# A change to a kernel

A Trainium2 kernel in raw Bass. Each change is traced through the code before it is run; then its result is given, and at the end why.

## The inputs

From the reference program:

~~~python
D_MODEL = 1024
BATCH = 1
SEQ = 512
DEPTH = 2
DEC_BATCH = 8
DEC_SEQ = 1
PAST_LEN = 4096
PAGE_SIZE = 128
N_MIXERS = 2
N_RET_LAYERS = (DEPTH + N_MIXERS - 1) // N_MIXERS
N_GDN_LAYERS = DEPTH // N_MIXERS
RET_HEADS = 4
RET_DK = D_MODEL // RET_HEADS
RET_DV = 2 * RET_DK
RET_IN = 2 * RET_HEADS * RET_DK + 2 * RET_HEADS * RET_DV
RET_CHUNK = 64
ROPE_BASE = 10000.0
GDN_HEADS = 8
GDN_DK = 128
GDN_DV = 128
GDN_QKV = GDN_HEADS * (2 * GDN_DK + GDN_DV)
GDN_IN = GDN_QKV + GDN_HEADS * GDN_DV + 2 * GDN_HEADS
CONV_W = 4
GDN_CHUNK = 64
D_FF = 2816
EPS = 1e-6
kernel_name = 'retention_gdn_macaron_decode_step'
_drawn_inputs = setup_inputs
def setup_inputs(seed: int = 0) -> dict:
    key = jax.random.key(seed)
    ks = jax.random.split(key, 17)
    f32 = jnp.float32
    def nrm(k, shape, scale):
        return jax.random.normal(k, shape, f32) * scale
    x_prompt = nrm(ks[0], (BATCH, SEQ, D_MODEL), 1.0)
    x_sample = nrm(ks[1], (DEC_BATCH, DEC_SEQ, D_MODEL), 1.0)
    state_ret = nrm(ks[2], (N_RET_LAYERS, DEC_BATCH, RET_HEADS, RET_DK, RET_DV), 1.0)
    state_gdn = nrm(ks[3], (N_GDN_LAYERS, DEC_BATCH, GDN_HEADS, GDN_DK, GDN_DV), 0.5)
    state_gdn_conv = nrm(ks[4], (N_GDN_LAYERS, DEC_BATCH, CONV_W - 1, GDN_QKV), 1.0)
    norm_g = 1.0 + nrm(ks[5], (DEPTH, 3, D_MODEL), 0.05)
    ffn_gu = nrm(ks[6], (DEPTH, 2, D_MODEL, 2 * D_FF), D_MODEL ** -0.5)
    ffn_down = nrm(ks[7], (DEPTH, 2, D_FF, D_MODEL), D_FF ** -0.5)
    ret_w_in = nrm(ks[8], (N_RET_LAYERS, D_MODEL, RET_IN), D_MODEL ** -0.5)
    ret_w_out = nrm(ks[9], (N_RET_LAYERS, RET_HEADS * RET_DV, D_MODEL), (RET_HEADS * RET_DV) ** -0.5)
    gdn_w_in = nrm(ks[10], (N_GDN_LAYERS, D_MODEL, GDN_IN), D_MODEL ** -0.5)
    gdn_conv_w = nrm(ks[11], (N_GDN_LAYERS, CONV_W, GDN_QKV), CONV_W ** -0.5)
    gdn_a_log = jnp.log(jax.random.uniform(ks[12], (N_GDN_LAYERS, GDN_HEADS), f32, 1.0, 16.0))
    dt = jnp.exp(jax.random.uniform(ks[13], (N_GDN_LAYERS, GDN_HEADS), f32, math.log(1e-3), math.log(1e-1)))
    gdn_dt_bias = dt + jnp.log(-jnp.expm1(-dt))
    gdn_norm_w = 1.0 + nrm(ks[14], (N_GDN_LAYERS, GDN_DV), 0.05)
    gdn_w_out = nrm(ks[15], (N_GDN_LAYERS, GDN_HEADS * GDN_DV, D_MODEL), (GDN_HEADS * GDN_DV) ** -0.5)
    final_g = 1.0 + nrm(ks[16], (D_MODEL,), 0.05)
    return {'x_prompt': x_prompt, 'x_sample': x_sample, 'state_ret': state_ret, 'state_gdn': state_gdn,
            'state_gdn_conv': state_gdn_conv, 'norm_g': norm_g, 'ffn_gu': ffn_gu, 'ffn_down': ffn_down,
            'ret_w_in': ret_w_in, 'ret_w_out': ret_w_out, 'gdn_w_in': gdn_w_in, 'gdn_conv_w': gdn_conv_w,
            'gdn_a_log': gdn_a_log, 'gdn_dt_bias': gdn_dt_bias, 'gdn_norm_w': gdn_norm_w,
            'gdn_w_out': gdn_w_out, 'final_g': final_g}
def setup_inputs(seed=0):
    import zlib
    import numpy as np
    out = dict(_drawn_inputs(seed))
    spreads = {}
    factors = {'gdn_norm_w': 2.707}
    for name, (base, spread) in spreads.items():
        noise = np.random.default_rng([zlib.crc32(name.encode()), seed]).standard_normal(out[name].shape)
        drawn = base * np.exp(spread * noise) if base else spread * noise
        out[name] = __import__('jax').numpy.asarray(drawn.astype(out[name].dtype))
    for name, factor in factors.items():
        out[name] = (out[name] * factor).astype(out[name].dtype)
    return out
~~~

## The kernel

This version passes the check below. Parts that the changes do not touch are left out, as marked.

~~~python
from contextlib import ExitStack
import concourse.bass as bass
from concourse import mybir
F32 = mybir.dt.float32
F32R = mybir.dt.float32r
ALU = mybir.AluOpType
ACT = mybir.ActivationFunctionType
P = 128
D, SEQ, DEC = 1024, 512, 8
KT = D // P
NTOK = SEQ + DEC
HALF = NTOK // 2
# ... lines 13 to 16 left out
RH, RK, RV = 4, 256, 512
RET_SCALE = RK ** -0.5
RING = 4
class Steps:
    def __init__(self, names):
        self.names, self.seen = names.split(), 0
    def __call__(self, name, turn):
        return turn * len(self.names) + self.names.index(name) + 1
    def did(self, name):
        assert self.names[self.seen % len(self.names)] == name, (name, self.names[self.seen % len(self.names)])
        self.seen += 1
# ... lines 28 to 37 stand in the diff
GH, GG, GC, LV = 8, 4, 4, 6
GDN_SLOTS, GDN_UNITS = 10, 24
GDN_SLOT_DONE = [0, 2, 4, 6, 8, 10, 12, 14, 16, 20, 24]
CONV, TAPS = 3 * D, 4
# ... lines 42 to 46 left out
def pairs(before, level, late, samples=None, early={}):
    out = []
    for p in range(2):
        both = (2 * p, 2 * p + 1)
        for group in before:
            out += [f"{n}.{c}" for c in both for n in group.split()]
        for l in range(1, LV + 1):
            for group in level:
                for c in both:
                    out += [f"{n}{l}.{c}" for n in group.split() if not (l == LV and n in ("b", "z"))]
                    if group == "a b" and l in early and c % 2 == 0:
                        out += [f"os{GC * p + b}" for b in early[l]]
            if samples and l in samples:
                out += [f"{n}{p}" for n in samples[l][0].split()]
                out += [f"{n}{GC * p + b}" for b in samples[l][1] for n in samples[l][2].split()]
        for group in late:
            out += [f"{n}.{c}" for c in both for n in group.split()]
    return " ".join(out)
def each(n, *names):
    return " ".join(f"{m}{i}" for i in range(n) for m in names)
PRE_T = Steps("cw ba tb bcol blast smp")
PRE_V = Steps("wg cw bf ba y m d di z w p0 p1 p2 p3 p4 p5 p6 l r sp a bcol cdl kd beb sma smb eab")
PRE_A = Steps("e na beta ebc cd kd ea")
# ... lines 70 to 72 left out
GDN_T = Steps(" ".join([
    "ct", " ".join((f"cs{TURN_AFTER[n]} " if n in TURN_AFTER else "") + (f"ln{LENGTH_AFTER[n]} " if n in LENGTH_AFTER else "")
                   + " ".join(f"bc{m}" for m in SPREAD_AFTER.get(n, [])) for n in range(16)),
    pairs(["br kt vt kk", "qk mt"], ["t", "a b"], ["u wk", "w o s"],
          early={3: (0,), 5: (2,)}, samples={1: ("r", (), ""), 2: ("", (0, 1), "wr"), 3: ("", (1,), "os"), 4: ("", (2, 3), "wr"), 5: ("", (3,), "os")}),
# ... lines 78 to 93 stand in the diff
        self.kind, self.slots, self.units, self.cols, self.norm, self.index = kind, slots, units, cols, norm, index
    def slot_done(self, k):
        return self.part0 + self.per_slot * (k - self.slot0 + 1)
    def unit_done(self, u):
# ... lines 98 to 128 left out
def build(nc, a, outs):
    with ExitStack() as ctx:
# ... lines 131 to 141 left out
        ones = sb("ones", [P, P])
        gains = sb("gains", [P, 56])
        gain_rows = sb("gain_rows", [56, P])
        eps = sb("eps", [P, 1])
# ... lines 146 to 148 left out
        ps = ctx.enter_context(nc.psum_tensor("ps", [P, 8, 512], F32))
# ... lines 150 to 156 left out
        parts_done = sem("parts_done")
# ... lines 158 to 178 left out
        ret_t, ret_v, ret_a, ret_p = sem("ret_t"), sem("ret_v"), sem("ret_a"), sem("ret_p")
# ... lines 180 to 185 left out
        gdn_t, gdn_v, gdn_a, gdn_p = sem("gdn_t"), sem("gdn_v"), sem("gdn_a"), sem("gdn_p")
# ... lines 187 to 198 left out
        def every(ap):
            return ap.rearrange("p (o n) -> p o n", o=1).broadcast_to([P, GG, P])
# ... lines 201 to 213 left out
        with ExitStack() as st:
# ... lines 215 to 217 left out
            rg = sb("rg", [P, 4, NTOK], stack=st)
            ro = sb("ro", [P, 4, SEQ], stack=st)
# ... lines 220 to 227 left out
            rinv_o = sb("rinv_o", [P, SEQ], stack=st)
# ... lines 229 to 231 left out
            o_s = sb("o_s", [P, 4, DEC], stack=st)
            osq_s = sb("osq_s", [P, 4, DEC], stack=st)
            rinv_s = sb("rinv_s", [P, DEC], stack=st)
            yh = sb("yh", [P, 4, NTOK], F32R, stack=st)
            with ExitStack() as scores:
                ktok = sb("ktok", [P, 4, RK], stack=scores)
                pt = sb("pt", [P, 1280], stack=scores)
            yl = sb("yl", [P, 4, NTOK], F32R, stack=st)
# ... lines 240 to 290 left out
        ut, negup, biglo = (gcon[:, n * P:(n + 1) * P] for n in range(3))
# ... lines 292 to 372 left out
        def _(pool):
# ... lines 374 to 441 left out
            def gdn_body(ph, g):
                T, V, A, Q = GDN_T, GDN_V, GDN_A, GDN_P
# ... lines 444 to 446 left out
                pool.wait_ge(parts_done, ph.part0 + GDN_UNITS * g)
# ... lines 448 to 453 left out
                pool.wait_ge(gdn_a, A("cse2", g))
# ... lines 455 to 458 left out
                add = lambda o, i0, i1, op: nc.gpsimd.tensor_tensor(o, i0, i1, op)
                for p in range(2):
                    both = [(2 * p + x_, chain[x_]) for x_ in range(2)]
                    for c, ch in both:
# ... lines 463 to 469 stand in the diff
                        add(ch["d1"][:], ch["d1"][:], heads(small[:, 6, c, h0:h0 + GG]), ALU.mult).then_inc(gdn_p, Q.did(f"d1b.{c}"))
                    for c, ch in both:
                        pool.wait_ge(gdn_v, V(f"L.{c}", g))
                        add(ch["la"][:], ch["d1"][:], every(levels[0]), ALU.mult).then_inc(gdn_p, Q.did(f"l0.{c}"))
                    for l in range(1, LV + 1):
                        for c, ch in both:
                            if l == 2:
                                pool.wait_ge(gdn_v, V(f"m0.{c}", g))
                            if l > 2:
                                pool.wait_ge(gdn_t, T(f"t{l - 2}.{c}", g))
                            add(ch["lb" if l % 2 else "la"][:], ch["d1"][:], every(levels[l]), ALU.mult).then_inc(gdn_p, Q.did(f"l{l}.{c}"))
                        if l in (2, 4):
                            for b in range(GC * p + l - 2, GC * p + l):
                                pool.wait_ge(g_landed[b % RING], 32 * g + 16 * p + 16)
                                pool.wait_ge(gdn_t, T(f"r{p}", g))
                                mine = g_ring[:, b % RING]
                                add(mine, mine, heads(eab[:, 0, h0:h0 + GG, b]), ALU.mult).then_inc(gdn_p, Q.did(f"se{b}"))
                    for c, ch in both:
                        pool.wait_ge(gdn_v, V("s0" if c == 0 else f"S.{c - 1}", g))
                        add(gs2[:], gs[:], heads(cdrep[:, c, h0:h0 + GG]), ALU.mult).then_inc(gdn_p, Q.did(f"s2.{c}"))
                    for b in range(GC * p, GC * p + GC):
                        pool.wait_ge(gdn_v, V(f"sn{b}", g))
                        pool.dma_start(state(outs[6], b), g_ring[:, b % RING]).then_inc(g_stored[b % RING], 16)
                    if p == 0:
                        for b in range(RING):
                            pool.wait_ge(g_stored[b], 32 * g + 16)
                            pool.wait_ge(gdn_t, T(f"os{b}", g))
# ... lines 497 to 524 left out
        def _(pe):
# ... lines 526 to 555 left out
            def ret_body(ph, h):
# ... lines 557 to 599 left out
                pe.wait_ge(ret_a, RET_A("v3", h))
                for e in range(4):
                    m_ = nc.tensor.transpose(ps[0:DEC, 7, e * P:(e + 1) * P], rv[:, e, SEQ:NTOK], ident[:])
                m_.then_inc(ret_t, RET_T.did("vs"))
                pe.wait_ge(ret_a, RET_A("vs", h))
                for e in range(4):
# ... lines 606 to 608 left out
                    m_.then_inc(ret_t, RET_T.did(f"o{e}"))
                for t in range(2):
                    pe.wait_ge(ret_a, RET_A(f"sq{t}", h))
# ... lines 612 to 614 left out
                    m_.then_inc(ret_t, RET_T.did(f"s{t}"))
                pe.wait_ge(ret_p, RET_P("sum3", h))
                pe.wait_ge(ret_a, RET_A("sq2", h))
                nc.tensor.matmul(ps[:, 6, :], ones[:], osum[:], start=True, stop=True).then_inc(ret_t, RET_T.did("n"))
                for g in range(4):
                    for b in (2 * g, 2 * g + 1):
                        if b < 2:
                            pe.wait_ge(ret_a, RET_A(f"s{b}", h))
                        else:
                            pe.wait_ge(ret_v, RET_V(f"u{b - 2}", h))
                        nc.tensor.matmul(ps[:, 4 + b % 2, :], sel[:, b, :], vtok_s[:], start=True, stop=True)\
                            .then_inc(ret_t, RET_T.did(f"b{b}"))
# ... lines 627 to 633 stand in the diff
                        pe.wait_ge(ret_v, RET_V(f"u{b}", h))
                        for e in range(4):
                            for t in range(2):
                                m_ = nc.tensor.matmul(ps[:, 7, e * DEC + b:e * DEC + b + 1],
# ... lines 638 to 648 stand in the diff
                        slot(6 + n // 4)
# ... lines 650 to 657 stand in the diff
                    for n, (w_, v) in enumerate(((hi_w, xh), (hi_w, xl), (lo_w, xh))):
                        for h in range(2):
                            m_ = nc.tensor.matmul(ps[:, 2 * q + h, 0:HALF], w_, v[:, t, h * HALF:(h + 1) * HALF],
                                                  start=t == 0 and n == 0, stop=t == KT - 1 and n == 2)
                return m_
# ... lines 663 to 672 left out
            def gdn_pre_after(n):
                if n == 0:
                    pe.wait_ge(pre_v, PRE_V("bf", 0))
                    pe.wait_ge(gdn_a, GDN_A("ctc", 0))
# ... lines 677 to 679 left out
                if n == 4:
# ... lines 681 to 683 left out
                    nc.tensor.matmul(ps[:, 6, 160:192], ones[:], a_tok, start=True, stop=True).then_inc(pre_t, PRE_T.did("blast"))
# ... lines 685 to 688 left out
            def gdn_body(ph, g):
                T, V, A, Q = GDN_T, GDN_V, GDN_A, GDN_P
                h0 = g * GG
                def v(name):
                    pe.wait_ge(gdn_v, V(name, g))
                def act_(name):
                    pe.wait_ge(gdn_a, A(name, g))
                def did(m_, name):
                    m_.then_inc(gdn_t, T.did(name))
# ... lines 698 to 769 left out
                for p in range(2):
                    both = [(2 * p + x_, 4 * x_, chain[x_]) for x_ in range(2)]
# ... lines 772 to 836 left out
                            nc.tensor.matmul(o, gs[:, h, :], ch["eb"][:, h, :], start=True, stop=False)
# ... lines 838 to 908 left out
        def _(act):
# ... lines 910 to 921 left out
            def root_of(m):
                act.wait_ge(ssq_sum, m + 1)
                nc.scalar.activation(halves(rinv[:]), ps[:, 6:8, 0:HALF], ACT.Sqrt, scale=1.0 / D,
                                     bias=eps[:, 0:1]).then_inc(ssq_root, 1)
# ... lines 926 to 930 left out
            def ret_body(ph, h, last):
                def split_next(j):
                    if not (last and j == RET_SLOTS - 1 and not ph.next_cols):
                        cols = ph.next_cols if last and j == RET_SLOTS - 1 else ph.cols
                        split(ph, ph.slot0 + RET_SLOTS * h + j + 1, (j + 1) % 2, cols,
                              ph.part0 + RET_UNITS * h + RET_SLOT_DONE[j])
# ... lines 937 to 941 left out
                for c in range(4):
                    act.wait_ge(ret_t, RET_T(f"v{c}", h))
                    nc.scalar.activation(vtok[:, c, :], ps[:, 4 + c, :], ACT.Copy).then_inc(ret_a, RET_A.did(f"v{c}"))
                act.wait_ge(ret_t, RET_T("vs", h))
                nc.scalar.activation(vtok_s[:], ps[0:DEC, 7, :], ACT.Copy).then_inc(ret_a, RET_A.did("vs"))
                for e in range(4):
                    act.wait_ge(ret_t, RET_T(f"o{e}", h))
                    nc.scalar.activation(ro[:, e, :], ps[:, 4 + e, :], ACT.Copy).then_inc(ret_a, RET_A.did(f"o{e}"))
                    if e >= 2:
                        act.wait_ge(ret_p, RET_P(f"sum{e - 2}", h))
                    nc.scalar.activation(osq[:, e % 2, :], ps[:, 4 + e, :], ACT.Square).then_inc(ret_a, RET_A.did(f"sq{e}"))
                split_next(4)
                if not first:
                    act.wait_ge(s_out_stored, 16 * h)
                for t in range(2):
                    act.wait_ge(ret_t, RET_T(f"s{t}", h))
                    nc.scalar.activation(s_out[:, t, :], ps[:, 4 + t, :], ACT.Copy).then_inc(ret_a, RET_A.did(f"s{t}"))
                act.wait_ge(ret_t, RET_T("n", h))
                nc.scalar.activation(rinv_o[:], ps[:, 6, :], ACT.Sqrt, scale=1.0 / RV, bias=eps[:, 0:1])\
                    .then_inc(ret_a, RET_A.did("root"))
                act.wait_ge(head_landed, 16 * h + 16)
                for g in range(4):
                    for b in (2 * g, 2 * g + 1):
# ... lines 965 to 979 stand in the diff
                    if last:
                        act.wait_ge(acc_free, ph.unit0 + RET_UNITS * h + 12 + n + 1)
                        scaled(ph.norm, n, n % 2, False)
            def gdn_pre_after(n):
                if n == 1:
                    act.wait_ge(pre_v, PRE_V("m", 0))
                    nc.scalar.activation(small[:, 1], small[:, 1], ACT.Exp).then_inc(pre_a, PRE_A.did("e"))
                    nc.scalar.activation(a_log[:], a_log[:], ACT.Exp).then_inc(pre_a, PRE_A.did("na"))
                    nc.scalar.activation(small[:, 6], ba[:, :, 0:GH], ACT.Sigmoid).then_inc(pre_a, PRE_A.did("beta"))
                if n == 5:
                    act.wait_ge(pre_v, PRE_V("kd", 0))
                    nc.scalar.activation(ebcol[:], bcol[:], ACT.Exp).then_inc(pre_a, PRE_A.did("ebc"))
                    nc.scalar.activation(cdrep[:], cdrep[:], ACT.Exp).then_inc(pre_a, PRE_A.did("cd"))
                    nc.scalar.activation(kdcol[:], kdcol[:], ACT.Exp).then_inc(pre_a, PRE_A.did("kd"))
                    nc.scalar.activation(small[:, 4, 4, :], small[:, 5, 4, :], ACT.Exp).then_inc(pre_a, PRE_A.did("ea"))
            def gdn_body(ph, g, last):
                T, V, A, Q = GDN_T, GDN_V, GDN_A, GDN_P
                def split_next(j):
                    cols = ph.next_cols if last and j == GDN_SLOTS - 1 else ph.cols
                    split(ph, ph.slot0 + GDN_SLOTS * g + j + 1, (j + 1) % 2, cols, ph.part0 + GDN_UNITS * g + GDN_SLOT_DONE[j])
                def t_(name):
                    act.wait_ge(gdn_t, T(name, g))
                def v(name):
                    act.wait_ge(gdn_v, V(name, g))
                t_("ct")
                nc.scalar.activation(c_old[:], ps[:, 6, 0:12 * 3 * DEC], ACT.Copy).then_inc(gdn_a, A.did("ctc"))
                for n in range(12):
# ... lines 1007 to 1011 left out
                    nc.scalar.activation(dst[:, n % 4, SEQ:NTOK], cv[:, n % 2, SEQ + 3:C_LEN:TAPS], ACT.Silu).then_inc(gdn_a, A.did(f"si{n}"))
                    if g == 0:
                        gdn_pre_after(n)
                    if n in (4, 8, 11):
# ... lines 1016 to 1019 left out
                        nc.scalar.activation(c_out[:, y_, :], ps[0:TAIL, 7, :], ACT.Copy).then_inc(gdn_a, A.did(f"cse{y_}"))
                    if n < 8:
# ... lines 1022 to 1025 left out
                        act.wait_ge(gdn_a, A(f"si{n}", g))
                        nc.scalar.activation(sq[:, n % 2, :], dst[:, n % 4, :], ACT.Square).then_inc(gdn_a, A.did(f"sq{n}"))
                    if n == 9:
                        t_("ln7")
                        act.wait_ge(eps_set, 6)
                        nc.scalar.activation(halves(roots[:]), ps[0:GH, 4:6, 0:HALF], ACT.Sqrt, scale=scale_q[:, 0:1], bias=eps_q[:, 0:1])\
# ... lines 1032 to 1038 stand in the diff
                        nc.scalar.activation(dst, by_head(bank), f_).then_inc(gdn_a, A.did(name))
                    for c, bb, ch in both:
# ... lines 1041 to 1050 stand in the diff
                    for l in range(1, LV + 1):
                        for c, bb, ch in both:
                            if l < LV:
                                t_(f"mt.{c}" if l == 1 else f"b{l - 1}.{c}")
                                none = levels[LV][:, P // 2:P // 2 + 2 ** l].rearrange("p (o j) -> p o j", o=1)
                                dst = blocks(flat(ch["t1"]), l, 0)
                                nc.scalar.activation(dst, none.broadcast_to([P, dst.shape[1], 2 ** l]), ACT.Copy)\
                                    .then_inc(gdn_a, A.did(f"z{l}.{c}"))
                        for c, bb, ch in both:
                            t_(f"t{l}.{c}")
                            nc.scalar.activation(blocks(flat(ch["t1"]), l, 1), blocks(ps[:, bb + 3, :], l, 1), ACT.Copy).then_inc(gdn_a, A.did(f"t{l}.{c}"))
                    for c, bb, ch in both:
                        t_(f"u.{c}")
                        copy(ch["u"][:], bb + 1, f"u.{c}")
                        t_(f"wk.{c}")
                        copy(ch["wk"][:], bb + 3, f"wk.{c}")
                    for c, bb, ch in both:
                        t_(f"o.{c}")
                        nc.scalar.activation(gq[:, :, c * P:(c + 1) * P], by_head(bb + 1), ACT.Copy).then_inc(gdn_a, A.did(f"oc.{c}"))
                act.wait_ge(acc_free, ph.unit0 + GDN_UNITS * g + 16)
                nc.scalar.activation(gz[:], gz[:], ACT.Silu).then_inc(gdn_a, A.did("sz"))
# ... lines 1072 to 1090 left out
            for ph in phases:
# ... lines 1092 to 1116 left out
                if ph.kind == "down":
                    def body(i, last):
                        for q in range(2):
# ... lines 1120 to 1127 left out
                            nc.scalar.activation(xh[:, t, :], x[:, t, :], ACT.Copy,
                                                 scale=gains[:, bass.ds(KT * ph.norm + t, 1)]).then_inc(x_high, 1)
# ... lines 1130 to 1135 left out
        def _(dve):
            def split(ph, k, s, cols):
                dve.wait_ge(w_high, k + 1)
                nc.vector.tensor_tensor(wl[:, s, 0:cols], raw[:, s, 0:cols], wh[:, s, 0:cols].bitcast(F32),
                                        ALU.subtract).then_inc(w_low, 1)
            def scaled_low(m, t):
                dve.wait_ge(x_high, KT * m + t + 1)
                nc.vector.scalar_tensor_tensor(xl[:, t, :], x[:, t, :], gains[:, bass.ds(KT * m + t, 1)],
                                               xh[:, t, :].bitcast(F32), ALU.mult, ALU.subtract).then_inc(x_low, 1)
            dve.wait_ge(gains_turned, 1)
            nc.vector.tensor_copy(gains[:], ps[:, 7, 0:56]).then_inc(gains_ready, 1)
            dve.wait_ge(gains_ready, 1)
            for t in range(KT):
                b = 2 * (t % 2)
                dve.wait_ge(parts_done, t + 1)
# ... lines 1151 to 1157 stand in the diff
                    if not (last and j == RET_SLOTS - 1 and not ph.next_cols):
                        cols = ph.next_cols if last and j == RET_SLOTS - 1 else ph.cols
                        split(ph, ph.slot0 + RET_SLOTS * h + j + 1, (j + 1) % 2, cols)
                def arrived(j):
                    dve.wait_ge(parts_done, ph.part0 + RET_UNITS * h + j + 1)
# ... lines 1163 to 1165 left out
                V, A, T = RET_V, RET_A, RET_T
                for j, (dst, scale, name) in enumerate(((rq, 1.0, "q"), (rk, RET_SCALE, "k"))):
                    split_next(j)
                    if first and j == 0:
                        dve.wait_ge(ssq_root, ph.norm)
                        nc.vector.reciprocal(rinv[:], rinv[:]).then_inc(ssq_inv, 1)
# ... lines 1172 to 1176 left out
                    if j or not first:
                        dve.wait_ge(ret_v, V("q", h) if j else V("yl", h - 1))
# ... lines 1179 to 1194 left out
                dve.wait_ge(ret_t, T("p0", h))
                nc.vector.tensor_tensor(pt[:, 0:512], ps[:, 4, :], head_c[:, 0:512], ALU.mult).then_inc(ret_v, V.did("pt0"))
                dve.wait_ge(ret_t, T("p1", h))
                nc.vector.tensor_tensor(pt[:, 512:896], ps[:, 5, 0:384], head_c[:, 0:384], ALU.mult).then_inc(ret_v, V.did("pt1"))
                dve.wait_ge(ret_t, T("p23", h))
                nc.vector.tensor_tensor(pt[:, 896:1152], ps[:, 6, 0:256], head_c[:, 0:256], ALU.mult)
                nc.vector.tensor_tensor(pt[:, 1152:1280], ps[:, 6, 256:384], head_c[:, 0:128], ALU.mult).then_inc(ret_v, V.did("pt23"))
                for name, c in (("k01", 0), ("k23", 2)):
                    dve.wait_ge(ret_t, T(name, h))
# ... lines 1204 to 1206 left out
                    m_.then_inc(ret_v, V.did(name))
                split_next(4)
                dve.wait_ge(ret_a, A("root", h))
                nc.vector.reciprocal(rinv_o[:], rinv_o[:]).then_inc(ret_v, V.did("ro"))
                for g in range(4):
                    for b in (2 * g, 2 * g + 1):
                        dve.wait_ge(ret_t, T(f"b{b}", h))
                        dve.wait_ge(ret_a, A(f"g{b}", h))
                        for t in range(2):
                            st_ = s_ring[:, b % RING, t, :]
# ... lines 1217 to 1250 stand in the diff
                    nc.vector.tensor_tensor(xt, pair(n), xt, ALU.add).then_inc(acc_free, 1)
                    if n == 3:
                        split_next(7)
                    if last:
                        scaled_low(ph.norm, n)
# ... lines 1256 to 1259 left out
            def gdn_pre(ph):
                dve.wait_ge(pre_landed, 96)
                own = gains[:, KT * (ph.norm - 1):KT * ph.norm].rearrange("p (t o) -> p t o", o=1)
                pre_did(nc.vector.tensor_tensor(wba[:], wba[:], own.broadcast_to([P, KT, 2 * GH]), ALU.mult), "wg")
# ... lines 1264 to 1266 left out
                nc.vector.reciprocal(rinv[:], rinv[:]).then_inc(ssq_inv, 1)
# ... lines 1268 to 1315 left out
                    did(nc.vector.tensor_tensor(kdcol[:], cdrep[:], bcol[:], ALU.subtract), "kd")
# ... lines 1317 to 1326 left out
            def gdn_body(ph, g, last):
                T, V, A, Q = GDN_T, GDN_V, GDN_A, GDN_P
                h0 = g * GG
                def split_next(j):
                    cols = ph.next_cols if last and j == GDN_SLOTS - 1 else ph.cols
                    split(ph, ph.slot0 + GDN_SLOTS * g + j + 1, (j + 1) % 2, cols)
                def t_(name):
                    dve.wait_ge(gdn_t, T(name, g))
                def v(name):
                    dve.wait_ge(gdn_v, V(name, g))
                def act_(name):
                    dve.wait_ge(gdn_a, A(name, g))
                def did(m_, name):
                    m_.then_inc(gdn_v, V.did(name))
# ... lines 1341 to 1387 left out
                def sample_step(p, l):
                    tt = nc.vector.tensor_tensor
                    first = GC * p
                    if l == 1:
# ... lines 1392 to 1396 left out
                        did(tt(w_, gv[:, :, SEQ + first:SEQ + first + GC], w_, ALU.subtract), f"wb{p}")
                        v(f"wb{p}")
                        did(tt(w_, w_, eab[:, 1, h0:h0 + GG, at_], ALU.mult), f"wc{p}")
                        v(f"wc{p}")
                    if l in (2, 4):
                        for b in range(first + l - 2, first + l):
                            t_(f"wr{b}")
                            did(tt(dg[b % 2], by_head(5 - 4 * (b % 2)), heads(gk[:, :, SEQ + b]), ALU.mult), f"kw{b}")
                            dve.wait_ge(gdn_p, Q(f"se{b}", g))
                            v(f"kw{b}")
                            did(tt(g_ring[:, b % RING], g_ring[:, b % RING], dg[b % 2], ALU.add), f"sn{b}")
                    if l in (3, 5):
                        for b in range(first + l - 3, first + l - 1):
                            t_(f"os{b}")
                            did(nc.vector.tensor_copy(gq[:, :, SEQ + b], ps[:, 5 - 4 * (b % 2), 0:GG]), f"oz{b}")
                    if l in (1, 3):
                        if l == 3:
# ... lines 1414 to 1420 stand in the diff
                    tt = nc.vector.tensor_tensor
                    hs = lambda t, c: heads(t[:, c, h0:h0 + GG])
                    for c, bb, ch in both:
                        if p:
                            t_(f"s.{c - 2}")
                            v(f"S.{c - 2}")
# ... lines 1427 to 1429 left out
                        did(tt(ch["t1"][:], every(ut), heads(small[:, 5, c, h0:h0 + GG]), ALU.mult), f"aut.{c}")
                    for c, bb, ch in both:
                        t_(f"br.{c}")
                        did(tt(ch["dd"][:], by_head(bb), hs(bcol, c), ALU.subtract), f"dd.{c}")
                    for c, bb, ch in both:
                        t_(f"kt.{c}")
                        did(tt(ch["kb"][:], by_head(bb + 1), hs(bebcol, c), ALU.mult), f"kb.{c}")
                        did(tt(ch["kd"][:], by_head(bb + 1), hs(kdcol, c), ALU.mult), f"kd.{c}")
# ... lines 1438 to 1443 stand in the diff
                    for c, bb, ch in both:
                        dve.wait_ge(gdn_p, Q(f"l0.{c}", g))
                        did(tt(ch["m"][:], every(ident[:]), ch["la"][:], ALU.subtract), f"m0.{c}")
                        t_(f"qk.{c}")
                        act_(f"d2.{c}")
# ... lines 1449 to 1454 stand in the diff
                            act_(f"mt.{c}" if l == 1 else f"t{l}.{c}")
                            v(f"m0.{c}" if l == 1 else f"b{l - 1}.{c}")
                            mine = blocks(flat(ch["mt"]), l, 1)
                            did(tt(mine, mine, blocks(ps[:, bb, :], l, 1), ALU.subtract), f"a{l}.{c}")
                            if l < LV:
                                t_(f"b{l}.{c}")
                                mine = blocks(flat(ch["m"]), l, 0)
                                did(tt(mine, mine, blocks(ps[:, bb + 2, :], l, 0), ALU.subtract), f"b{l}.{c}")
                        sample_step(p, l)
                    for c, bb, ch in both:
                        t_(f"w.{c}")
                        act_(f"u.{c}")
                        did(tt(ch["u"][:], ch["u"][:], by_head(bb), ALU.subtract), f"W.{c}")
                        t_(f"s.{c}")
                        dve.wait_ge(gdn_p, Q(f"s2.{c}", g))
                        did(tt(gs[:], gs2[:], by_head(bb + 2), ALU.add), f"S.{c}")
# ... lines 1471 to 1567 left out
def tables():
# ... lines 1569 to 1575 left out
    steps = (np.arange(RK // 2, dtype=f) * f(1 / (RK // 2 - 1))).astype(np.float64)
# ... lines 1577 to 1620 left out
~~~

## The check

Each version is built for the chip and then run in the instruction-level simulator with its race detector on. The run must end, and the outputs must be finite and agree with the reference within bounds. A version can fail by a data race, a semaphore race, a deadlock, NaN or inf, wrong values, a read of memory that it has not written, or a refusal by the build. The simulator fills memory that was never written with NaN and refuses most reads of bytes that still belong to an earlier tile.

## Change 1, to the kernel above

~~~diff
--- before.py
+++ after.py
@@ -28,10 +28,10 @@
         return 1
 RET_T = Steps("p0 p1 p23 k01 v0 v1 v2 k23 v3 vs o0 o1 o2 o3 s0 s1 n "
               "b0 b1 q0 q1 b2 b3 q2 q3 b4 b5 q4 q5 b6 b7 q6 q7 ns")
-RET_V = Steps("q k pt0 pt1 pt23 k01 k23 ro u0 u1 on0 y0 lo0 u2 u3 on1 y1 lo1 u4 u5 on2 y2 lo2 u6 u7 on3 y3 lo3 "
-              "os ossq rs osn ys yh yl")
+RET_V = Steps("q k pt0 pt1 pt23 k01 k23 ro u0 u1 on0 y0 lo0 u2 u3 on1 y1 lo1 u4 u5 on2 y2 lo2 u6 u7 on3 "
+              "os ossq rs osn y3 ys yh lo3 yl")
 RET_A = Steps("v0 v1 v2 v3 vs o0 sq0 o1 sq1 o2 sq2 o3 sq3 s0 s1 root "
-              "g0 g1 silu0 hi0 g2 g3 silu1 hi1 g4 g5 silu2 hi2 g6 g7 silu3 hi3 rs")
+              "g0 g1 silu0 hi0 g2 g3 silu1 hi1 g4 g5 silu2 hi2 g6 g7 rs silu3 hi3")
 RET_P = Steps("sum0 sum1 sum2 sum3")
 RET_UNITS, RET_SLOTS = 20, 8
 RET_SLOT_DONE = [0, 2, 4, 6, 8, 10, 12, 16, 20]
@@ -78,16 +78,16 @@
     each(4, "nn"), each(4, "nb")]))
 GDN_V = Steps(" ".join([
     "uz s0", each(11, "ux", "ca", "cb", "cc", "cd"), "ri ux11 ca11 cb11 cc11 cd11", each(8, "dq"),
-    pairs(["aut", "dd", "kb kd vb", "L", "m0 pt qd"], ["a b"], ["W S"],
+    pairs(["aut", "dd", "kb kd vb", "n2", "L", "m0 pt qd"], ["a b"], ["W S"],
           {1: ("wa wb wc", (0, 1), "dg"), 2: ("", (0, 1), "kw sn"), 3: ("", (0, 1, 2, 3), "oz"), 4: ("", (2, 3), "kw sn"),
            5: ("", (2, 3), "oz")}).replace("oz2 oz3", "dg2 dg3", 1).replace("oz6 oz7", "dg6 dg7", 1),
     "rn", each(4, "y", "yz"), each(4, "lo")]))
 GDN_A = Steps(" ".join([
     "ctc", each(4, "si", "sq"), "si4 cse0 sq4 si5 sq5 si6 sq6 si7 sq7 si8 cse1 si9 rt si10 si11 cse2",
-    pairs(["eb", "d2 d1", "mt"], ["z", "t"], ["u wk", "oc"]),
+    pairs(["eb", "d1", "d2", "mt"], ["z", "t"], ["u wk", "oc"]),
     "sz", each(4, "nsq"), "nrt", each(4, "hi")]))
 GDN_P = Steps(" ".join([
-    pairs(["n2 n1", "d1b", "l0"], ["l"], ["s2"], {2: ("", (0, 1), "se"), 4: ("", (2, 3), "se")})]))
+    pairs(["n1", "d1b", "l0"], ["l"], ["s2"], {2: ("", (0, 1), "se"), 4: ("", (2, 3), "se")})]))
 class Phase:
     def __init__(self, kind, slots, units, cols, norm, index):
         self.per_slot, self.per_unit = max(slots, units) // slots, max(slots, units) // units
@@ -463,7 +463,6 @@
                         pool.wait_ge(gdn_v, V(f"dd.{c}", g))
                         if p == 0:
                             pool.wait_ge(c_stored, 144 * (g + 1))
-                        add(ch["d2"][:], ch["dd"][:], every(negup), ALU.add).then_inc(gdn_p, Q.did(f"n2.{c}"))
                         add(ch["d1"][:], ch["dd"][:], every(biglo), ALU.add).then_inc(gdn_p, Q.did(f"n1.{c}"))
                     for c, ch in both:
                         pool.wait_ge(gdn_a, A(f"d1.{c}", g))
@@ -627,7 +626,7 @@
                     if g % 2 == 0:
                         slot(4 + g // 2)
                     pe.wait_ge(acc_free, ph.unit0 + RET_UNITS * h + 8 + g - 1)
-                    in_products(g % 2, (4 + g // 2) % 2, False, g % 2).then_inc(parts_done, 1)
+                    in_products(g % 2, (4 + g // 2) % 2, False, g % 2, range(0, 4))
                     for b in (2 * g, 2 * g + 1):
                         if b == 0:
                             pe.wait_ge(ret_a, RET_A("sq3", h))
@@ -638,11 +637,14 @@
                                                       s_ring[:, b % RING, t, e * P:(e + 1) * P],
                                                       rq[:, t, SEQ + b:SEQ + b + 1], start=t == 0, stop=t == 1)
                         m_.then_inc(ret_t, RET_T.did(f"q{b}"))
-                pe.wait_ge(ret_v, RET_V("ossq", h))
-                pe.wait_ge(ret_a, RET_A("root", h))
-                for e in range(4):
-                    m_ = nc.tensor.matmul(ps[:, 6, 0:DEC], ones[:], osq_s[:, e, :], start=e == 0, stop=e == 3)
-                m_.then_inc(ret_t, RET_T.did("ns"))
+                    if g == 3:
+                        in_products(g % 2, (4 + g // 2) % 2, False, g % 2, range(4, 6))
+                        pe.wait_ge(ret_v, RET_V("ossq", h))
+                        pe.wait_ge(ret_a, RET_A("root", h))
+                        for e in range(4):
+                            m_ = nc.tensor.matmul(ps[:, 6, 0:DEC], ones[:], osq_s[:, e, :], start=e == 0, stop=e == 3)
+                        m_.then_inc(ret_t, RET_T.did("ns"))
+                    in_products(g % 2, (4 + g // 2) % 2, False, g % 2, range(6 if g == 3 else 4, KT)).then_inc(parts_done, 1)
                 pe.wait_ge(ret_v, RET_V("yl", h))
                 for n in range(KT):
                     if n % 4 == 0:
@@ -650,8 +652,8 @@
                     pe.wait_ge(acc_free, ph.unit0 + RET_UNITS * h + 12 + n - 1)
                     m_ = products(n % 2, n // 4, 4, (n % 4) * P, 4 * P, yh, yl, 0, True, True)
                     m_.then_inc(parts_done, 1)
-            def in_products(q, s, paired, g):
-                for t in range(KT):
+            def in_products(q, s, paired, g, steps=range(KT)):
+                for t in steps:
                     c = 2 * P * t
                     cols = slice(c + g, c + 2 * P, 2) if paired else slice(c + g * P, c + (g + 1) * P)
                     hi_w, lo_w = wh[:, s, cols], wl[:, s, cols]
@@ -965,15 +967,16 @@
                         act.wait_ge(s_landed[b % RING], 32 * h + 16 * (b // RING) + 16)
                         nc.scalar.activation(s_ring[:, b % RING], s_ring[:, b % RING], ACT.Copy, scale=head_c[:, SEQ + 4:SEQ + 5])\
                             .then_inc(ret_a, RET_A.did(f"g{b}"))
+                    if g == 3:
+                        act.wait_ge(ret_t, RET_T("ns", h))
+                        nc.scalar.activation(rinv_s[:], ps[:, 6, 0:DEC], ACT.Sqrt, scale=1.0 / RV, bias=eps[:, 0:1])\
+                            .then_inc(ret_a, RET_A.did("rs"))
                     act.wait_ge(acc_free, ph.unit0 + RET_UNITS * h + 8 + g + 1)
                     nc.scalar.activation(rg[:, g, :], rg[:, g, :], ACT.Silu).then_inc(ret_a, RET_A.did(f"silu{g}"))
                     act.wait_ge(ret_v, RET_V(f"y{g}", h))
                     nc.scalar.activation(yh[:, g, 0:SEQ], ro[:, g, :], ACT.Copy).then_inc(ret_a, RET_A.did(f"hi{g}"))
                     if g % 2 == 1:
                         split_next(5 + g // 2)
-                act.wait_ge(ret_t, RET_T("ns", h))
-                nc.scalar.activation(rinv_s[:], ps[:, 6, 0:DEC], ACT.Sqrt, scale=1.0 / RV, bias=eps[:, 0:1])\
-                    .then_inc(ret_a, RET_A.did("rs"))
                 for n in range(KT):
                     if n == 3:
                         split_next(7)
@@ -1032,7 +1035,6 @@
                             .then_inc(gdn_a, A.did("rt"))
                 split_next(6)
                 split_next(7)
-                split_next(8)
                 for p in range(2):
                     both = [(2 * p + x_, 4 * x_, chain[x_]) for x_ in range(2)]
                     def copy(dst, bank, name, f_=ACT.Copy):
@@ -1041,10 +1043,13 @@
                         v(f"dd.{c}")
                         copy(ch["eb"][:], bb, f"eb.{c}", ACT.Exp)
                     for c, bb, ch in both:
-                        act.wait_ge(gdn_p, Q(f"n2.{c}", g))
-                        nc.scalar.activation(ch["d2"][:], ch["d2"][:], ACT.Exp).then_inc(gdn_a, A.did(f"d2.{c}"))
                         act.wait_ge(gdn_p, Q(f"n1.{c}", g))
                         nc.scalar.activation(ch["d1"][:], ch["d1"][:], ACT.Exp, scale=-1.0).then_inc(gdn_a, A.did(f"d1.{c}"))
+                    for c, bb, ch in both:
+                        v(f"n2.{c}")
+                        nc.scalar.activation(ch["d2"][:], ch["d2"][:], ACT.Exp).then_inc(gdn_a, A.did(f"d2.{c}"))
+                    if p == 0:
+                        split_next(8)
                     for c, bb, ch in both:
                         t_(f"mt.{c}")
                         copy(ch["mt"][:], bb + 2, f"mt.{c}")
@@ -1151,7 +1156,9 @@
                 nc.vector.tensor_copy(x[:, t, 0:SEQ], ps[:, b, :])
                 m_ = nc.vector.tensor_copy(x[:, t, SEQ:NTOK], ps[:, b + 1, 0:DEC])
                 m_.then_inc(acc_free, 1)
-                scaled_low(0, t)
+                if t:
+                    scaled_low(0, t - 1)
+            scaled_low(0, KT - 1)
             split(phases[0], 0, 0, SLOT)
             def ret_body(ph, h, last):
                 def split_next(j):
@@ -1217,34 +1224,37 @@
                             m_ = nc.vector.scalar_tensor_tensor(st_, ps[:, 4 + b % 2, :], rk[:, t, SEQ + b:SEQ + b + 1], st_,
                                                                 ALU.mult, ALU.add)
                         m_.then_inc(ret_v, V.did(f"u{b}"))
+                    dve.wait_ge(ret_v, V("ro", h))
+                    nc.vector.tensor_tensor(ro[:, g, :], ro[:, g, :], rinv_o[:], ALU.mult).then_inc(ret_v, V.did(f"on{g}"))
+                    if g == 3:
+                        dve.wait_ge(ret_t, T("q7", h))
+                        nc.vector.tensor_copy(o_s[:].rearrange("p e b -> p (e b)"), ps[:, 7, 0:4 * DEC]).then_inc(ret_v, V.did("os"))
+                        dve.wait_ge(ret_v, V("os", h))
+                        nc.vector.tensor_tensor(osq_s[:], o_s[:], o_s[:], ALU.mult).then_inc(ret_v, V.did("ossq"))
+                        dve.wait_ge(ret_a, A("rs", h))
+                        nc.vector.reciprocal(rinv_s[:], rinv_s[:]).then_inc(ret_v, V.did("rs"))
+                        dve.wait_ge(ret_v, V("rs", h))
+                        nc.vector.tensor_tensor(o_s[:], o_s[:], rinv_s[:].rearrange("p (e b) -> p e b", e=1).broadcast_to([P, 4, DEC]),
+                                                ALU.mult).then_inc(ret_v, V.did("osn"))
                     arrived(8 + g)
                     nc.vector.tensor_tensor(halves(rg[:, g, :]), pair(g), halves(rinv[:]), ALU.mult).then_inc(acc_free, 1)
-                    dve.wait_ge(ret_v, V("ro", h))
-                    nc.vector.tensor_tensor(ro[:, g, :], ro[:, g, :], rinv_o[:], ALU.mult).then_inc(ret_v, V.did(f"on{g}"))
                     dve.wait_ge(ret_a, A(f"silu{g}", h))
                     dve.wait_ge(ret_v, V(f"on{g}", h))
                     nc.vector.tensor_tensor(ro[:, g, :], ro[:, g, :], rg[:, g, 0:SEQ], ALU.mult).then_inc(ret_v, V.did(f"y{g}"))
+                    if g == 3:
+                        dve.wait_ge(ret_v, V("osn", h))
+                        nc.vector.tensor_tensor(o_s[:], o_s[:], rg[:, :, SEQ:NTOK], ALU.mult).then_inc(ret_v, V.did("ys"))
+                        dve.wait_ge(ret_v, V("ys", h))
+                        nc.vector.tensor_copy(yh[:, :, SEQ:NTOK], o_s[:]).then_inc(ret_v, V.did("yh"))
                     dve.wait_ge(ret_a, A(f"hi{g}", h))
                     nc.vector.tensor_tensor(yl[:, g, 0:SEQ], ro[:, g, :], yh[:, g, 0:SEQ].bitcast(F32), ALU.subtract)\
                         .then_inc(ret_v, V.did(f"lo{g}"))
+                    if g == 3:
+                        dve.wait_ge(ret_v, V("yh", h))
+                        nc.vector.tensor_tensor(yl[:, :, SEQ:NTOK], o_s[:], yh[:, :, SEQ:NTOK].bitcast(F32), ALU.subtract)\
+                            .then_inc(ret_v, V.did("yl"))
                     if g % 2 == 1:
                         split_next(5 + g // 2)
-                dve.wait_ge(ret_t, T("q7", h))
-                nc.vector.tensor_copy(o_s[:].rearrange("p e b -> p (e b)"), ps[:, 7, 0:4 * DEC]).then_inc(ret_v, V.did("os"))
-                dve.wait_ge(ret_v, V("os", h))
-                nc.vector.tensor_tensor(osq_s[:], o_s[:], o_s[:], ALU.mult).then_inc(ret_v, V.did("ossq"))
-                dve.wait_ge(ret_a, A("rs", h))
-                nc.vector.reciprocal(rinv_s[:], rinv_s[:]).then_inc(ret_v, V.did("rs"))
-                dve.wait_ge(ret_v, V("rs", h))
-                nc.vector.tensor_tensor(o_s[:], o_s[:], rinv_s[:].rearrange("p (e b) -> p e b", e=1).broadcast_to([P, 4, DEC]),
-                                        ALU.mult).then_inc(ret_v, V.did("osn"))
-                dve.wait_ge(ret_v, V("osn", h))
-                nc.vector.tensor_tensor(o_s[:], o_s[:], rg[:, :, SEQ:NTOK], ALU.mult).then_inc(ret_v, V.did("ys"))
-                dve.wait_ge(ret_v, V("ys", h))
-                nc.vector.tensor_copy(yh[:, :, SEQ:NTOK], o_s[:]).then_inc(ret_v, V.did("yh"))
-                dve.wait_ge(ret_v, V("yh", h))
-                nc.vector.tensor_tensor(yl[:, :, SEQ:NTOK], o_s[:], yh[:, :, SEQ:NTOK].bitcast(F32), ALU.subtract)\
-                    .then_inc(ret_v, V.did("yl"))
                 for n in range(KT):
                     arrived(12 + n)
                     xt = halves(x[:, n, :])
@@ -1414,7 +1424,6 @@
                             v(f"sn{first + 1}")
                         for b in range(first + l - 1, first + l + 1):
                             did(tt(dg[b % 2], every(ident[:]), heads(wt[:, :, b]), ALU.mult), f"dg{b}")
-                split_next(8)
                 v("dq7")
                 for p in range(2):
                     both = [(2 * p + x_, 4 * x_, chain[x_]) for x_ in range(2)]
@@ -1438,6 +1447,9 @@
                         t_(f"vt.{c}")
                         did(tt(ch["vb"][:], by_head(bb + 2), heads(small[:, 6, c, h0:h0 + GG]), ALU.mult), f"vb.{c}")
                     for c, bb, ch in both:
+                        v(f"dd.{c}")
+                        did(tt(ch["d2"][:], ch["dd"][:], every(negup), ALU.add), f"n2.{c}")
+                    for c, bb, ch in both:
                         t_(f"kk.{c}")
                         dve.wait_ge(gdn_p, Q(f"d1b.{c}", g))
                         did(tt(ch["d1"][:], by_head(bb + 3), ch["d1"][:], ALU.mult), f"L.{c}")
@@ -1449,6 +1461,8 @@
                         did(tt(ch["d2"][:], by_head(bb + 1), ch["d2"][:], ALU.mult), f"pt.{c}")
                         act_(f"eb.{c}")
                         did(tt(ch["eb"][:], gq[:, :, c * P:(c + 1) * P], ch["eb"][:], ALU.mult), f"qd.{c}")
+                    if p == 0:
+                        split_next(8)
                     for l in range(1, LV + 1):
                         for c, bb, ch in both:
                             t_(f"a{l}.{c}")
~~~

### Trace

1. Hunks in order.
   - RET_V moves `os ossq rs osn` ahead of `y3` and `ys yh` ahead of `lo3`; RET_A moves `rs` ahead of `silu3`.
   - GDN_V gains `n2`, GDN_P loses it, and GDN_A takes `d1` before `d2`.
   - Pool loses the add into `d2`.
   - PE cuts `in_products` into step ranges around the q products and `ns` (banks 2q, 2q+1, 6, 7).
   - `in_products` takes `steps`.
   - ACT's `rs` moves into g == 3; its `split_next(8)` moves behind d2 of p == 0; d1 and d2 swap.
   - DVE's start delays `scaled_low` by one t.
   - DVE's retention tail moves into g == 3.
   - DVE's `split_next(8)` moves behind qd of p == 0, and DVE takes the `n2` add.

2. Step lists against issue order.
   - DVE at g=3 issues u6 u7 on3 os ossq rs osn y3 ys yh lo3 yl, exactly the new RET_V. For g<3 it issues u u on y lo, as listed.
   - ACT at g=3 issues g6 g7 rs silu3 hi3, as RET_A lists.
   - GDN_V expands to kb.0 kd.0 vb.0 kb.1 kd.1 vb.1 n2.0 n2.1 L.0 L.1, and the code loops the same way.
   - GDN_A gives eb.0 eb.1 d1.0 d1.1 d2.0 d2.1 mt.0, matching.
   - GDN_P gives n1.0 n1.1 d1b.0 d1b.1, matching.
   - No `did` assertion fires.

3. Does splitting `in_products` break accumulation?
   - For g=3, q=1: steps 0–3 open banks 2 and 3 with start at t=0, n=0. Steps 4, 5, 6, 7 follow, with stop at t=7, n=2.
   - Between them the q products write bank 7 and `ns` writes bank 6.
   - The Trainium skill's PSUM page says a first matmul clears written bits only in its own bank and quadrants. Banks 2 and 3 therefore keep theirs.
   - For g=0..2 the ranges are 0–3 and 4–7, so all eight steps run once. The single `parts_done` increment stays on the last matmul.

4. Is there a cycle at g=0?
   - PE issues b0, b1, half the input product, then q0, which waits `sq3` and `u0`.
   - DVE reaches u0 from `b0` and ACT's `g0`, with no parts wait before it. u1 follows likewise.
   - q1 completes, PE finishes steps 4–7, and `parts_done` releases `arrived(8)`.
   - DVE frees the unit, ACT runs silu0, DVE y0, ACT hi0, DVE lo0. The circle does not close.

5. A middle trip, g=1.
   - PE's b2 waits u0 and b3 waits u1. q2 waits u2, which DVE issues after lo0 and which needs ACT's g2, issued after hi0.
   - All of these follow g=0's part, already signalled.
   - ACT's `split_next(5)` asks for RET_SLOT_DONE[5] = 10 parts, meaning g=0 and g=1 complete. PE reaches that without the split, because g=0 and g=1 read slot 4, split by `split_next(3)`.

6. The last trip, g=3.
   - PE: b6, b7, steps 0–3 after `acc_free` base+10, q6, q7, steps 4–5, then `ossq` and `root`.
   - DVE: u7, on3, `q7`, os, ossq, then waits ACT's `rs`.
   - ACT: g7, then waits `ns`, which needs ossq and root. Both are upstream.
   - ACT performs rs before its `acc_free` base+12 wait; DVE takes rs and osn, then `arrived(11)`, which PE gives after `ns`. The chain runs straight.
   - `split_next(6)` needs 12 parts, just given; PE's `slot(6)` was split at g=1.

7. Data order in the moved tail.
   - `ys` reads all of `rg[:, :, SEQ:NTOK]`. DVE has already waited `silu3`, and ACT's earlier silus are lower counts.
   - `ys` waits `osn`, `yh` waits `ys`, `yl` waits `yh`.
   - lo3 waits hi3; ACT's hi3 writes `yh[:, 3, 0:SEQ]` while DVE writes columns SEQ onward, so the bytes are disjoint.
   - PE waits `yl`, the last count, so every yh and yl piece is present.
   - `on` moved ahead of `arrived` keeps its `ro` wait, and y waits `on`.
   - Bank 6 is read by ACT rs before yl, and PE's next head comes after yl.

8. The start-up delay: `scaled_low(0, t-1)` follows the copies of t, and `scaled_low(0, KT-1)` covers t=7, so t=0..7 each run once in order. Each waits `x_high` t+1. The x copies are released earlier relative to it, so no new blocking appears.

9. DVE's n2.
   - It waits `dd.{c}`, its own previous result.
   - negup is a slice of `gcon`, the tensor holding ut, which aut already reads.
   - All operands are SBUF tensors, legal on VectorE.
   - ACT's d2 waits `n2`, and pt waits `d2`.
   - For p=1, d2's old content (pt) is read by PE's o product. PE orders w, o, s, and DVE waits `s.{c-2}` before aut.
   - For the next g, S.3 required s.3 first.
   - Reuse of dd: DVE passes d1b, hence n1, before writing dd again.

10. The Pool wait that no longer covers d2.
   - `pool.wait_ge(c_stored, 144 * (g + 1))` stood before the d2 and d1 writes at p == 0. It now stands only before d1.
   - Does d2 share bytes with a stored buffer? DVE's n2 has no printed `c_stored` wait before it.
   - The allocations of `chain` and `c_out`, and DVE's lines 1427–1429, are left out. No printed line shows d2 lying over `c_out`.
   - t1, dd, kb, kd and eb are written in the passing kernel without a printed store wait.
   - This stays an open risk, not a shown fault.

11. The moved `split_next(8)`.
   - GDN_SLOT_DONE[8] = 16 is unchanged. Slot 9 goes to buffer 1 after slot 7.
   - ACT splits after d2.1, which needs DVE's n2.1. DVE's half follows qd.1, needing d2 and eb, both before ACT's split.
   - ACT's mt comes after the split, and DVE's a1 after its own.
   - The order of slots 8, 9, 10 in `w_high` is kept, since `split_next(7)` still precedes it.

12. Does d1 before d2 on ACT starve anything? d1 waits Pool's n1, which needs dd and c_stored; `n2.{c}` does not depend on ACT's `d1.{c}`. L waits d1b after d1. No loop forms.

13. Weighing: the counts, PSUM groups and dependency chains close. The riskiest printed access is `ns` amid the open group in banks 2 and 3, closed by its target `ps[:, 6, 0:DEC]`. The leftover risk is a data race on d2 against the convolution stores, which the printed lines do not establish. The forecast is a pass.

Verdict before the run: it passes the check (chance of passing: 69 in 100).

### Result

The version passed the check.

## Why change 1 passed

A near version failed with a data race:

~~~text
RaceCondition: Single-core race (core 0)
READ(u_0) without proper synchronization with prior op WRITE(u_0) which is DVE instruction #938, but this READ is only synchronized with DVE instructions through #937.
Prior Instruction I-15561 : DVE TensorTensor wait:S[gdn_t]>=30 out=[dt.float32@u_0_set:[[512, 128], [1, 512]]] in=[dt.float32@ps_set:[[4096, 128], [1, 512]], dt.float32@bcol_set:[[32, 128], [1, 4], [0, 128]]] op=AluOpType.subtract  update:S[gdn_v]++1
Current Instruction I-15574 : DVE TensorTensor out=[dt.float32@d2_0_set:[[512, 128], [1, 512]]] in=[dt.float32@u_0_set:[[512, 128], [1, 512]], dt.float32@gcon_set+128:[[1288, 128], [0, 4], [1, 128]]] op=AluOpType.add  update:S[gdn_v]++1
~~~

From that version to this one (the hunks that bear on the fault; 8 others are left out):

~~~diff
--- before.py
+++ after.py
@@ -1439,4 +1448,5 @@
                         did(tt(ch["vb"][:], by_head(bb + 2), heads(small[:, 6, c, h0:h0 + GG]), ALU.mult), f"vb.{c}")
                     for c, bb, ch in both:
+                        v(f"dd.{c}")
                         did(tt(ch["d2"][:], ch["dd"][:], every(negup), ALU.add), f"n2.{c}")
                     for c, bb, ch in both:
~~~

The most delicate new access is the `n2` add on DVE. It reads `ch["dd"]`, which DVE itself wrote under `dd.{c}`. In the near version nothing stands before that add to order the two. The message names exactly this pair: I-15561 writes `u_0` by a subtract with `bcol`, and I-15574 reads `u_0` and adds a slice of `gcon` into `d2_0`. The printed name `u_0` shows that `ch["dd"]` and the `u` buffer are one memory. The read counted as synchronized only through #937, while the write is #938.

In the passing version the line `v(f"dd.{c}")` precedes the add, so DVE waits on `gdn_v` until `dd.{c}` has completed. The rule comes from the message: the checker wants a wait or an explicit drain even between two DVE instructions, when the later reads what the earlier wrote. The Trainium skill's VectorE page agrees that its drain makes no same-engine read-after-write safe.

The add used to run on Pool, whose `pool.wait_ge(gdn_v, V(f"dd.{c}", g))` stood before it. Moving it left that protection behind, and the new line restores it. The later overwrite of `u_0` by ACT is ordered too: ACT's `d2` waits `n2.{c}` earlier in its stream.

In the near version seven DVE instructions lie between the pair. The page measured that one intervening op removed staleness, so harm on a chip is doubtful (not run).

The trace in hindsight. The forecast was right. Step 9 decided it with "It waits `dd.{c}`", though it gave the line no weight, and step 13 named the `ns` product as riskiest instead. Step 9 did not notice that `ch["dd"]` and the `u` buffer are one memory, which only the message shows; ACT's wait on `n2.{c}` covers it.

Step 10 left open a race between `d2` and the convolution stores, resting on left-out allocations. The pass settles that the checker found none. Step 11 rests partly on left-out lines for PE's parts, and the pass settles that no deadlock arose there. The step-list matches of step 2 and the g=3 chain of step 6 are borne out by the run.

To carry over. When an elementwise step moves from Pool to DVE, check that the wait on its input's producer moves with it, even if that producer is now an earlier instruction on the same DVE queue.
